# A change to a kernel

A Trainium2 kernel in raw Bass. Each change is traced through the code before it is run; then its result is given, and at the end why.

## The inputs

From the reference program:

~~~python
D_MODEL = 1024
BATCH = 1
SEQ = 512
DEPTH = 2
N_EVEN = (DEPTH + 1) // 2
N_ODD = DEPTH // 2
D_FF = 2816
POOL_WINDOWS = (2, 4, 8, 16)
POOL_GROUPS = len(POOL_WINDOWS)
POOL_DIM = D_MODEL // 2
POOL_GROUP_DIM = POOL_DIM // POOL_GROUPS
MLA_HEADS = 8
QK_NOPE_DIM = D_MODEL // 16
QK_ROPE_DIM = D_MODEL // 32
QK_HEAD_DIM = QK_NOPE_DIM + QK_ROPE_DIM
V_HEAD_DIM = D_MODEL // 16
Q_LORA_RANK = 3 * D_MODEL // 8
KV_LORA_RANK = D_MODEL // 4
ROPE_THETA = 10000.0
Q_BLOCK = 128
MIX_IN_EVEN = POOL_DIM + Q_LORA_RANK + KV_LORA_RANK + QK_ROPE_DIM
MIX_OUT_EVEN = POOL_DIM + MLA_HEADS * V_HEAD_DIM
CONV_DIM = D_MODEL
CONV_WIDTH = 3
NORM_EPS = 1e-6
DEPTH_2 = 1
MIX_WIDTH = D_MODEL
FNET_WIDTH = MIX_WIDTH // 2
FNET_GROUPS = 4
FNET_GROUP_DIM = FNET_WIDTH // FNET_GROUPS
HEAD_DIM = 64
N_Q_HEADS = (MIX_WIDTH - FNET_WIDTH) // HEAD_DIM
N_KV_HEADS = 2
GQA_GROUP = N_Q_HEADS // N_KV_HEADS
ATTN_WIDTH = N_Q_HEADS * HEAD_DIM
KV_WIDTH = N_KV_HEADS * HEAD_DIM
GRID_W = 64
def setup_inputs(seed=0):
    out = dict(first_inputs(seed))
    for name, value in second_inputs(seed + 1).items():
        if name != "x":
            out[name + "_2"] = value
    return out
def setup_inputs(seed=0):
    import zlib
    import numpy as np
    out = dict(_drawn_inputs(seed))
    spreads = {}
    factors = {'a_q_a_norm': 8.0,
     'a_kv_a_norm': 5.697,
     'a_q_head_norm': 8.0,
     'a_k_head_norm': 8.0,
     'ffn1_norm_2': 4.35,
     'mix_norm_2': 3.957,
     'fnet_b_2': 29.45,
     'q_norm_2': 8.0,
     'k_norm_2': 8.0,
     'ffn2_norm_2': 4.732}
    for name, (base, spread) in spreads.items():
        noise = np.random.default_rng([zlib.crc32(name.encode()), seed]).standard_normal(out[name].shape)
        drawn = base * np.exp(spread * noise) if base else spread * noise
        out[name] = __import__('jax').numpy.asarray(drawn.astype(out[name].dtype))
    for name, factor in factors.items():
        out[name] = (out[name] * factor).astype(out[name].dtype)
    return out
~~~

## The kernel

This version passes the check below. Parts that the changes do not touch are left out, as marked.

~~~python
from collections import namedtuple
from contextlib import ExitStack
import numpy as np
import concourse.bass as bass
from concourse import mybir
from concourse.alu_op_type import AluOpType as ALU
F = mybir.dt.float32
R = mybir.dt.float32r
ACT = mybir.ActivationFunctionType
AX = mybir.AxisListType.X
T = 512
D = 1024
KT = D // 128
# ... lines 14 to 20 left out
BLOCKED = 12
PLAIN_KS = (*range(BLOCKED), 20, 21)
# ... lines 23 to 39 left out
HERE = "here"
# ... lines 41 to 50 left out
class Waits:
    def __init__(self, e, counting):
        self.e, self.counting, self.seen = e, counting, {}
    def wait_ge(self, event, name):
        if name is HERE:
            value = event.n
        elif isinstance(name, int):
            value = name
        elif self.counting:
            value = event.value.get(name, 1)
        else:
            value = event.value[name]
        if value > self.seen.get(event, 0):
            self.seen[event] = value
            self.e.wait_ge(event.sem, value)
class Counting:
    def wait_ge(self, *a, **k):
        return self
# ... lines 69 to 74 left out
def rows_of(w, k0, k1, n0, n1):
    return w[k0:k1, n0:n1].rearrange("(k p) n -> p k n", p=min(128, k1 - k0))
def chunks(w, k0, k1, n0, n1, per=None):
# ... lines 78 to 80 left out
    for k in range(k0, k1, per * 128):
# ... lines 82 to 92 left out
def chunks_rest(wg, wu, parts):
    f = wg.shape[1]
    n = f - GROUPED
    return [([(0, (0, n), 0, rows_of(wg, k0, k1, GROUPED, f)), (0, (n, 2 * n), 0, rows_of(wu, k0, k1, GROUPED, f))],
             2 * n, (k1 - k0) // 128) for k0, k1 in parts]
def chunks_ffn(s, wg, wu, wd):
    got = chunks_rest(wg, wu, FIRST if s == 1 else REST)
    for n0 in range(0, GROUPED, 512):
        blocks = {}
        for kh in range(2):
            for name, w, k0 in (("B11", wg, 0), ("B12", wu, 0), ("B21", wg, 512), ("B22", wu, 512)):
                k = k0 + 256 * kh
                blocks[name, kh] = ([(0, (0, 512), 0, rows_of(w, k, k + 256, n0, n0 + 512))], 512, 2)
        got.append((s, n0 == 0, blocks))
    for t0, t1, per in DOWN:
        if t0 == 4:
            blocks = {}
            for kh in range(2):
                for name, k0, n0 in (("B11", 0, 0), ("B12", 0, 512), ("B21", 512, 0), ("B22", 512, 512)):
                    k = 128 * BLOCKED + k0 + 256 * kh
                    blocks[name, kh] = ([(0, (0, 512), 0, rows_of(wd, k, k + 256, n0, n0 + 512))], 512, 2)
            got.append((s, None, blocks))
        got += chunks(wd, 0, 128 * BLOCKED, 128 * t0, 128 * t1, per) + chunks(wd, GROUPED, wd.shape[0], 128 * t0, 128 * t1)
# ... lines 116 to 122 left out
def plan(stream):
# ... lines 124 to 138 left out
    for c in stream:
# ... lines 140 to 154 left out
        for name in UNITS:
            for kh in range(2):
                b11, b12, b21, b22 = (("raw", raw[b, kh]) for b in ("B11", "B12", "B21", "B22"))
                part = ("part", kh + (2 if first is None else 0))
                source, total = {
                    "t1": (b12, (b11, b12, None) if first is None or first and s in ADDED_FIRST else (b12, b11, ALU.add)), "t2": (part, (b22, b12, ALU.add)),
                    "t3": (b11, (part, b11, ALU.subtract)), "t4": (part, (b21, part, ALU.add if first and kh else None)),
# ... lines 162 to 170 left out
def weight_stream(a):
# ... lines 172 to 174 left out
    for n0, n1 in ((0, 256), (256, 512), (896, 1024), (1024, 1184), (512, 768), (768, 896)):
        got += chunks(wi, 0, D, n0, n1, 8 if n1 - n0 == 128 else 4)
# ... lines 177 to 183 left out
    for k0 in (0, 512):
        for n0 in range(256 if k0 == 0 else 0, D, 256):
            got += chunks(a["a_w_out"][0], k0, k0 + 512, n0, n0 + 256)
    for s, w, l in ((3, "ffn2", 0), (4, "ffn1", 1)):
        got += chunks_ffn(s, a[w + "_w_gate"][l], a[w + "_w_up"][l], a[w + "_w_down"][l])
    for m in range(KT):
        for part in (1, 2, 0):
            n0 = part * D + m * 128
            got += chunks(a["c_w_in"][0], 0, D, n0, n0 + 128, 8)
    got += chunks_down(a["c_w_out"][0], D)
    got += chunks_ffn(6, a["ffn2_w_gate"][1], a["ffn2_w_up"][1], a["ffn2_w_down"][1])
    got += chunks_ffn(7, a["ffn1_w_gate_2"], a["ffn1_w_up_2"], a["ffn1_w_down_2"])
    for n0, n1 in ((1024, 1280), (512, 1024), (0, 256), (256, 512)):
        got += chunks(a["w_in_2"], 0, D, n0, n1)
# ... lines 198 to 200 left out
    for k0 in (0, 512):
        for n0 in range(0, D, 256):
            got += chunks(a["w_out_2"], k0, k0 + 512, n0, n0 + 256)
    got += chunks_ffn(9, a["ffn2_w_gate_2"], a["ffn2_w_up_2"], a["ffn2_w_down_2"])
    return got
def build(nc, a, out):
    ctx = ExitStack()
    with ctx:
# ... lines 209 to 211 left out
        def sb(name, shape, dt):
# ... lines 213 to 215 left out
            return nc.alloc_sbuf_tensor_at(name, shape, dt, offset=at)
        mm, whi, act, wlo, dve, pool = (Event(sem(n)) for n in ("mm", "whi", "act", "wlo", "dve", "pool"))
# ... lines 218 to 221 left out
        turned_in = [Event(sem(f"turned_in{m}")) for m in range(6)]
        X = sb("X", [128, KT, T], F)
        Xh_at = -(-(place[0] - 128) // 256) * 256 + 128
        Xh = sb("Xh", [128, KT, T], R)
        Xl_at = -(-(place[0] - 128) // 256) * 256 + 128
        Xl = sb("Xl", [128, KT, T], R)
        raw = [sb(f"raw{i}", [128, CAP], F) for i in PLAIN]
        wh = [sb(f"wh{i}", [128, CAP], R) for i in PLAIN]
        wl = [sb(f"wl{i}", [128, CAP], R) for i in PLAIN]
# ... lines 231 to 234 left out
        identR = sb("identR", [128, 128], R)
        onesR = sb("onesR", [128, 128], R)
        maskR = sb("maskR", [128, 128], R)
# ... lines 238 to 241 left out
        sq_at = -(-(place[0] - 128) // 256) * 256 + 128
# ... lines 243 to 246 left out
        diag = sb("diag", [128, 2, T], R)
        r4h = sb("r4h", [128, 4], R)
        r4l = sb("r4l", [128, 4], R)
# ... lines 250 to 258 left out
            return par[:, c:c + n]
        ident = col("ident", 0, 128)
        loads, units, release, sums_before, sum_behind, adds, group_loads = plan(weight_stream(a))
        stage_at = -(-(stage_base - 128) // 256) * 256 + 128
        def at(name, shape, dt, offset):
            return nc.alloc_sbuf_tensor_at(name, shape, dt, offset=stage_at + offset)
        H = at("H", [128, 22, 4, 128], F, 0)
        Hrest = at("Hrest", [128, 4, 256], F, 20 * 2048)
        Qf = [at(f"Qf{j}", [128, 4, 256], F, 16384 + 4096 * j) for j in range(3)]
        Hl = at("Hl", [128, 22, T], R, 0)
        Sf = [at(f"Sf{j}", [128, 4, 256], F, 4096 * j) for j in range(4)]
        Sh = [at(f"Sh{j}", [128, 4, 256], R, 45056 + 8192 * j) for j in range(4)]
        Sl = [at(f"Sl{j}", [128, 4, 256], R, 49152 + 8192 * j) for j in range(4)]
        part = [at(f"part{j}", [128, CAP], F, 77824 + 4096 * j) for j in range(2)]
        part += [at("part2", [128, CAP], F, 90112), nc.alloc_sbuf_tensor_at("part3", [128, CAP], F, offset=acc_at)]
        totals = part
        Dh = [nc.alloc_sbuf_tensor_at(f"Dh{j}", [128, 4, 256], R, offset=Xh_at + 4096 * j) for j in range(4)]
        Df = [nc.alloc_sbuf_tensor_at(f"Df{j}", [128, 4, 256], F, offset=Xl_at + 4096 * j) for j in range(4)]
        Dl = [nc.alloc_sbuf_tensor_at(f"Dl{j}", [128, 4, 256], R, offset=Xl_at + 4096 * j) for j in range(4)]
        wh.append(at("wh3", [128, CAP], R, 86016))
        wl.append(at("wl3", [128, CAP], R, 90112))
        raw += [at(f"raw{i}", [128, CAP], F, 94208 + 4096 * (i - 3)) for i in range(3, N_RAW)]
        Hh0, Hh16, Hh20 = at("Hh0", [128, 16, T], R, 45056), at("Hh16", [128, 4, T], R, 77824), at("Hh20", [128, 2, T], R, 86016)
        fin = at("fin", [128, KT, T], F, 94208)
# ... lines 283 to 288 stand in the diff
        squares5 = at("squares5", [128, 4, 4, 128], F, 77824)
        squares4 = nc.alloc_sbuf_tensor_at("squares4", [128, 2, 4, 128], F, offset=acc_at)
        def squares(m):
            return {3: squares3, 4: squares4, 5: squares5}[m][:, :, :, :] if m > 2 else H[:, 4 * m + 8:4 * m + 12, :, :]
        def block_moves(s, m):
            spans = [slice(32 * i, 32 * i + 32) for i in range(4)]
            for j in spans:
                for i in spans:
                    if m != 4:
                        k = 4 * min(m, 4)
                        yield H[j, k:k + 4, :, i], squares(m)[i, :, :, j]
                    else:
                        whole = (FFN[s][0] - GROUPED - j.start + 127) // 128
                        yield H[j, 20:20 + whole, :, i], squares4[i, 0:whole, :, j]
        def move_of(k):
            return 4 if k >= 20 else 5 if k >= 16 else k // 4
        def Hh(k):
            return Hh0[:, k, :] if k < 16 else Hh16[:, k - 16, :] if k < 20 else Hh20[:, k - 20, :]
        def source_of(n):
            where, i = units[n].source
            return (raw[loads[i].slot] if where == "raw" else part[i])[:, 0:units[n].nk * units[n].width]
        def part_of(n, bufs):
            return bufs[units[n].slot][:, 0:units[n].nk * units[n].width]
# ... lines 312 to 314 left out
        aRB = sb("a_RB", [128, 10, T], R)
        aQT = [sb(f"a_QT{i}", [128, 2, T], R) for i in range(2)]
        aKT = [sb(f"a_KT{i}", [128, 2, T], R) for i in range(2)]
        aV = sb("a_V", [128, 4, 8, 2, 64], R)
# ... lines 319 to 339 left out
        Y = [sb(n, [128, KT, T], R) for n in ("c_Yh", "c_Yl")]
# ... lines 341 to 343 left out
        gRB = sb("g_RB", [128, 8, T], R)
        gKT = sb("g_KT", [128, 2, 2, T], R)
        gV = sb("g_V", [128, 4, 2, 2, 64], R)
        gABh, gABl = (sb(n, [128, 4, 4, 128], R) for n in ("g_ABh", "g_ABl"))
        gQS = sb("g_QS", [128, 8, T], R)
        gfold = [sb(f"g_fold{i}", [128, T + 2], F) for i in range(2)]
        gZ = [sb(n, [128, 4, 128], R) for n in ("g_Zh", "g_Zl")]
# ... lines 351 to 390 left out
        def turned(m, k):
# ... lines 392 to 431 left out
        def tensor_program(e, w):
# ... lines 433 to 504 left out
            def last_tile(s, half):
# ... lines 506 to 531 left out
                for part, (q0, q1) in enumerate(HALVES):
                    name = ("down", s, 7, part)
                    bank = take(LAST[part][0], name)
                    for i, k in enumerate(PLAIN_KS):
# ... lines 536 to 539 left out
                        if k == 21 and half:
                            mm2(bank[:, q0:q1], h[:, kk, :], l[:, kk, :], Hh(k)[:, q0:q1], True, name)
                        else:
                            mm3(bank[:, q0:q1], h[:, kk, :], l[:, kk, :], Hh(k)[:, q0:q1], Hl[:, k, q0:q1], k == 0, k == 21,
# ... lines 544 to 573 left out
                        ready(k + kk)
                        sl = slice(128 * t, 128 * t + 128)
                        names = [("rest", s, t)] if last else []
                        if (kk, t) == order[-1]:
                            names.append(("used", u))
                        mm3(into[t][:, 0:2 * n], Xh[:, k + kk, sl], Xl[:, k + kk, sl], h[:, kk, :], l[:, kk, :],
                            k + kk == 0, last, *names)
                    k += nk
                    if hooks:
                        hooks.pop(0)()
            def product(s, g, into, name, lh, ll, kh0, column, start, amid=nothing):
                for kh in range(2):
                    u, h, l, _ = chunk()
                    for kk in range(2):
                        k, end = kh0 + 2 * kh + kk, kh == 1 and kk == 1
                        for i in range(2):
                            sl = slice(column + 128 * i, column + 128 * i + 128)
                            names = [("used", u)] if kk and i else []
                            if end and i:
                                names.append((name, s, g))
                            mm3(into[:, i, :], lh[:, k, sl], ll[:, k, sl], h[:, kk, :], l[:, kk, :],
                                start and kh == 0 and kk == 0, end, *names, again=not start)
                    if kh == 0:
# ... lines 597 to 603 stand in the diff
                        return Hh(k0 + k)[:, q0:q0 + 256], Hl[:, k0 + k, q0:q0 + 256]
                    return parts
                def sums(j):
                    def parts(k):
                        w.wait_ge(act, ("Dh", s, j))
                        w.wait_ge(dve, ("Dl", s, j))
                        return Dh[j][:, k, :], Dl[j][:, k, :]
                    return parts
                def turned_product(p, name, parts, start=True):
                    into = take_pair(p, (name, s))
                    for kh in range(2):
                        u, h, l, _ = chunk()
                        for kk in range(2):
                            rh, rl = parts(2 * kh + kk)
                            for f in range(4):
                                fresh = start and f % 2 == 0 and kh == 0 and kk == 0
                                names = [("used", u)] if kk and f == 3 else []
                                if kh and kk and f == 3:
                                    names.append((name, s))
                                sl, q = slice(128 * f, 128 * f + 128), slice(256 * (f % 2), 256 * (f % 2) + 256)
                                o, again = into[:, f // 2, q], not fresh
                                e.matmul(o, l[:, kk, sl], rh, start=fresh, stop=True, skip_group_check=again)
                                e.matmul(o, h[:, kk, sl], rl, start=False, stop=True, skip_group_check=True)
# ... lines 627 to 638 stand in the diff
                rest(s)
                def made(j):
                    w.wait_ge(act, ("Sh", s, j))
                    w.wait_ge(dve, ("Sl", s, j))
                a, b, d, x = pairs_of(s)
                for g in range(5):
                    product(s, g, take_pair(a, ("A", s, g)), "A", Xh, Xl, 0, 0, True,
                            stats(s, stat_bank(s))[0] if g == 0 and s == 1 else nothing)
                    made(2)
                    product(s, g, take_pair(x, ("E", s, g)), "E", Sh[2], Sl[2], 0, 0, True)
                    made(1)
                    product(s, g, take_pair(b, ("B", s, g)), "B", Sh[1], Sl[1], 0, 0, True)
                    made(0)
                    product(s, g, take_pair(d, ("D", s, g)), "D", Sh[0], Sl[0], 0, 0, True)
                    product(s, g, take_pair(b, ("B2", s, g)), "B2", Xh, Xl, 4, 256, True)
                    product(s, g, take_pair(a, ("A2", s, g)), "A2", Xh, Xl, 4, 0, False)
                    made(3)
                    product(s, g, take_pair(x, ("E2", s, g)), "E2", Sh[3], Sl[3], 0, 0, False)
                mm.also(("xused", s))
                half = last_block(s) < 128
                for t0, t1, _ in DOWN if s < 9 else DOWN[0:-1]:
                    if t0 == 4:
                        blocked(s)
                    into = [take(down_bank(s, t), ("down", s, t)) for t in range(t0, t1)]
# ... lines 663 to 725 left out
            def attention(m, prepare, fill):
# ... lines 727 to 744 left out
                def output(h, part):
# ... lines 746 to 751 left out
                    w.wait_ge(act, ("turned", s, 4 * h + 1 + 2 * part))
                    w.wait_ge(dve, ("turned", s, 4 * h + 1 + 2 * part))
                    for j in js:
                        q0 = max(lo, 128 * j) if m.causal else lo
# ... lines 756 to 758 left out
                        e.matmul(bank[:, q0:hi], v, m.PTl[:, j, q0:hi], start=j == 0, stop=False)
                        i = e.matmul(bank[:, q0:hi], v, m.PTh[:, j, q0:hi], start=False, stop=j == js[-1])
# ... lines 761 to 816 left out
            def mixer_mla(s):
# ... lines 818 to 826 left out
                mm.also(("xused", s))
# ... lines 828 to 840 left out
                def latents(k0, kt, t):
                    sl = slice(t * 128, t * 128 + 128)
                    for k in range(k0, k0 + kt):
                        w.wait_ge(act, ("lat", s, k))
                        w.wait_ge(dve, ("lat", s, k))
                    return [(aRB[:, k, sl], aRB[:, 5 + k, sl]) for k in range(k0, k0 + kt)]
# ... lines 847 to 894 left out
            def mixer_conv(s):
# ... lines 896 to 900 left out
                mm.also(("xused", s))
# ... lines 902 to 905 left out
            def mixer_fnet(s):
                hooks = [nothing, *stats(s, 3, 4)]
                ready = x_ready(s)
                for blk, width in enumerate((256, 512)):
                    into = [4 * (1 - blk) + t for t in range(4)]
                    k0 = 0
                    while k0 < KT:
                        n, h, l, nk = chunk()
                        for t in range(4):
                            sl = slice(t * 128, t * 128 + 128)
                            if k0 == 0:
                                into[t] = take(into[t], ("tok", s, blk, t))
                            for k in range(nk):
                                kk = k0 + k
# ... lines 920 to 924 left out
                        k0 += nk
# ... lines 926 to 929 left out
                mm.also(("xused", s))
# ... lines 931 to 998 left out
        def scalar_program(e, w):
# ... lines 1000 to 1016 left out
            def use(chunks=1):
                for _ in range(chunks):
                    used[0] += 1
                    while split[0] < len(units) and split[0] - units[split[0]].ahead < used[0]:
                        high()
# ... lines 1022 to 1039 left out
            def copy(dst, src, *names, scale=1.0):
                e.activation(dst, src, ACT.Copy, scale=scale).then_inc(act.up(*names), 1)
# ... lines 1042 to 1053 left out
            def residual(s, kt, gain):
                for t0, t1, per in DOWN if s < 9 else DOWN[0:-1]:
                    if t0 > 0 or s == 5:
                        use(-(-kt // per))
                    for t in range(t0, t1):
                        if gain:
                            x_high(s, t, gain, "xused", s)
# ... lines 1061 to 1067 left out
            def hidden_high(s, k):
                rows = last_block(s) if k == 21 else 128
                w.wait_ge(mm, (("D", "B", "E", "E2", "E2", "E2")[k // 4], s, 4))
                w.wait_ge(turned_in[move_of(k)], ("turned", s, move_of(k)))
                if k == 8:
                    w.wait_ge(turned_in[3], ("turned", s, 3))
                copy(Hh(k)[0:rows, :], H[0:rows, k, :, :].rearrange("p t q -> p (t q)"), ("hh", s, k))
# ... lines 1075 to 1086 left out
            def ffn(s):
# ... lines 1088 to 1110 left out
                for g in range(5):
                    for u in range(14):
# ... lines 1113 to 1117 left out
                                w.wait_ge(mm, ("rest", s, t))
                                w.wait_ge(pool, ("r4", s))
                                e.activation(U2[:, t // 2, 256 * (t % 2):256 * (t % 2) + n], banks[rest_bank(s, t)][:, 0:n],
                                             ACT.Silu, scale=r4[s % 2][:, t:t + 1]).then_inc(act.up(("rest", s, t)), 1)
                        if u == 2 and g == 0:
                            w.wait_ge(dve, ("S3", s))
                            copy(Sh[0][:, :, :], Sf[0][:, :, :], ("Sh", s, 0))
                        if u == 3:
                            w.wait_ge(mm, ("A", s, g))
                            w.wait_ge(dve, ("gated", s, g))
                            copy(U2[:, :, :], pairs[pairs_of(s)[0]][:, :, :], ("U1", s, g), ("read", ("A", s, g)))
                        if u == 5 and g == 0:
                            w.wait_ge(dve, ("S4", s))
                            copy(Sh[3][:, :, :], Sf[3][:, :, :], ("Sh", s, 3))
                        if u == 10:
                            silu_late(s, g)
                        if u in (10, 11, 12) and g == 4:
                            for k in PLAIN_KS[2 * u - 20:2 * u - 18]:
                                hidden_high(s, k)
                if s == 1:
                    constants()
                for p in range(14):
                    if p in (0, 4, 8, 12):
# ... lines 1141 to 1159 stand in the diff
                        w.wait_ge(mm, ("dA", s))
                        copy(U2[:, :, :], pairs[pairs_of(s)[0]][:, :, :], ("dU1", s), ("read", ("dA", s)))
                for t in range(4):
                    use()
                    output(s, t, gain)
                for t0, t1, _ in DOWN[2:] if s < 9 else DOWN[2:-1]:
                    if t0 > 4:
                        use(3)
                    for t in range(t0, t1):
                        output(s, t, gain)
            def attention(m, prepare, fill):
                s = m.s
                def exponentials(k):
                    n, P = m.cols(k), m.P[k % len(m.P)]
                    w.wait_ge(dve, ("nb", s, k))
                    if k >= len(m.P):
                        w.wait_ge(mm, ("turn", s, k - len(m.P)))
                    elif not m.causal:
                        w.wait_ge(mm, ("kt", s, 1))
                        w.wait_ge(pool, ("tok", s, 1, 3))
                    e.activation(P[:, 0:n], banks[bank_of["score", s, k]][:, 0:n], ACT.Exp, **exp_args(m, k),
                                 accum_out=m.L[:, k:k + 1]).then_inc(act.up(("exp", s, k), ("read", ("score", s, k))), 1)
                def normalise(k):
# ... lines 1183 to 1188 left out
                def turned_high(k):
                    w.wait_ge(mm, ("turn", s, k))
                    w.wait_ge(mm, ("out", s, k // 4 - 1, k % 4 // 2) if k >= 4 else ("ahead", s))
                    copy(turned(m, k)[0], banks[bank_of["turn", s, k]][:, 0:m.cols(k)].rearrange("p (c q) -> p c q", q=128),
                         ("turned", s, k))
                def put(h):
                    rows, g = m.q_rows(h), 4 + h // 2
                    w.wait_ge(mm, ("out", s, h, 1))
                    w.wait_ge(mm, ("xused", s))
# ... lines 1198 to 1233 left out
            def mixer_mla(s):
# ... lines 1235 to 1267 left out
                w.wait_ge(act, HERE)
                e.activation(akrs[:, :, :], akrm[:, :, :], ACT.Square).then_inc(act.up(("krs", s)), 1)
                use()
                w.wait_ge(mm, ("xused", s))
# ... lines 1272 to 1333 left out
            def mixer_fnet(s):
# ... lines 1335 to 1384 left out
                w.wait_ge(mm, ("xused", s))
# ... lines 1386 to 1423 left out
            for part, (q0, q1) in enumerate(HALVES):
                w.wait_ge(dve, ("x", 9, 7, part))
                e.activation(fsq[:, q0:q1], X[:, 7, q0:q1], ACT.Square).then_inc(act.up(("fsq", part)), 1)
# ... lines 1427 to 1431 left out
        def vector_program(e, w):
# ... lines 1433 to 1437 left out
            def add(n):
# ... lines 1439 to 1444 left out
                w.wait_ge(dve, HERE)
                e.tensor_tensor(half_of(units[n].source), half_of(a), half_of(b), op).then_inc(dve.up(("t", n)), 1)
            def low():
# ... lines 1448 to 1456 left out
                e.tensor_tensor(part_of(n, wl), source_of(n), part_of(n, wh).bitcast(F), ALU.subtract).then_inc(
# ... lines 1458 to 1460 left out
            def use(chunks=1):
                for _ in range(chunks):
                    used[0] += 1
                    while split[0] < len(units) and split[0] - units[split[0]].ahead < used[0]:
                        low()
            def tt(dst, a, b, op, *names):
                e.tensor_tensor(dst, a, b, op).then_inc(dve.up(*names), 1)
# ... lines 1468 to 1474 left out
            def add_square(dst, *names):
# ... lines 1476 to 1478 left out
                w.wait_ge(dve, HERE)
# ... lines 1480 to 1486 left out
            def x_low(s, t, gain, *free):
# ... lines 1488 to 1490 left out
                stt(Xl[:, t, :], X[:, t, :], col(gain, t), Xh[:, t, :].bitcast(F), ALU.mult, ALU.subtract, ("xl", s, t))
# ... lines 1492 to 1500 left out
            def norm(s, b=6):
                variance(small[s % 2], b, D, ("stat", s), ("var", s))
# ... lines 1503 to 1505 left out
                for i, part in enumerate((r4h, r4l)):
                    w.wait_ge(dve, HERE)
                    tt(diag[:, i, :].rearrange("p (t q) -> p t q", t=4), bc(ident, 1, [128, 4, 128]),
                       bc(part[:, :].bitcast(F), 2, [128, 4, 128]), ALU.mult, ("diag", s))
                    if i == 0:
                        tt(r4l[:, :], r4[s % 2][:, :], r4h[:, :].bitcast(F), ALU.subtract)
# ... lines 1512 to 1520 left out
            def residual(s, tile_bank, kt, factor, gain):
                for t0, t1, per in DOWN if s < 9 else DOWN[0:-1]:
                    if t0 > 0 or s == 5:
                        use(-(-kt // per))
                    for t in range(t0, t1):
# ... lines 1526 to 1528 left out
                        if gain:
                            x_low(s, t, gain, "xused", s)
                        x_square(s, t)
            def hidden_low(s, k):
                rows = last_block(s) if k == 21 else 128
                dst = Hl[:, k, :] if rows == 128 else Hh(k)[rows:2 * rows, :]
                w.wait_ge(act, ("hh", s, k))
                tt(dst, H[0:rows, k, :, :].rearrange("p t q -> p (t q)"), Hh(k)[0:rows, :].bitcast(F), ALU.subtract,
                   ("hl", s, k))
            def turn_squares(s, m, *ks):
# ... lines 1539 to 1541 left out
                for k in ks:
                    e.transpose(squares(m)[:, k, :, :], H[:, 4 * min(m, 4) + k, :, :]).then_inc(dve.up(("squares", s, m)), 1)
# ... lines 1544 to 1548 left out
            def gate(s, g, first):
                for i in range(2):
                    t = first + i
                    h = H[:, 4 * g:4 * g + 4, t, :]
# ... lines 1553 to 1563 left out
            def last_sum(s, g):
                x = pairs[pairs_of(s)[3]]
                w.wait_ge(mm, ("E2", s, g))
                tt(hidden(g, 0), blocks(x), blocks(U2), ALU.subtract, ("C12", s, g), ("read", ("E2", s, g)))
            def hidden(g, first):
                return H[:, 4 * g:4 * g + 4, first:first + 2, :].rearrange("p k t f -> p t k f")
            def blocks(ap):
                return ap[:, :, :].rearrange("p t (k f) -> p t k f", k=4)
            def ffn(s):
# ... lines 1573 to 1580 left out
                tt(Sf[2][:, :, :], Qf[1][:, :, :], Sf[2][:, :, :], ALU.subtract, ("S1", s))
                use()
                w.wait_ge(act, ("Sh", s, 2))
                tt(Sl[2][:, :, :], Sf[2][:, :, :], Sh[2][:, :, :].bitcast(F), ALU.subtract, ("Sl", s, 2))
                w.wait_ge(dve, ("S1", s))
                w.wait_ge(act, ("first half", s))
                tt(Sf[1][:, :, :], Qf[0][:, :, :], Sf[2][:, :, :], ALU.subtract, ("N2", s))
                for t in late_squares(s):
                    x_square(s - 1, t)
                if s not in SUMMED_LATE:
                    variance(small[s % 2], stat_bank(s), D, ("stat", s), ("var", s))
                use()
                w.wait_ge(act, ("Sh", s, 1))
                tt(Sl[1][:, :, :], Sf[1][:, :, :], Sh[1][:, :, :].bitcast(F), ALU.subtract, ("Sl", s, 1))
                use()
                if s in SUMMED_LATE:
                    variance(small[s % 2], stat_bank(s), D, ("stat", s), ("var", s))
                a, b, d, x = (pairs[p] for p in pairs_of(s))
                for g in range(5):
                    for u in range(14):
                        if u == 1 and g > 0:
                            gate(s, g - 1, 0)
                        if u == (5 if g == 0 else 6):
                            w.wait_ge(act, ("U1", s, g))
                            w.wait_ge(mm, ("B", s, g))
                            tt(U2[:, :, :], U2[:, :, :], b[:, :, :], ALU.subtract, ("U2", s, g), ("read", ("B", s, g)))
                        if u == 8:
                            w.wait_ge(mm, ("D", s, g))
                            w.wait_ge(dve, ("U2", s, g))
                            tt(U3[:, :, :], d[:, :, :], U2[:, :, :], ALU.add, ("U3", s, g), ("read", ("D", s, g)))
                            w.wait_ge(mm, ("E", s, g))
                            w.wait_ge(dve, ("U3", s, g))
                            for m in {2: (0,), 3: (1,), 4: (2,)}.get(g, ()):
                                w.wait_ge(turned_in[m], ("turned", s, m))
                            tt(hidden(g, 2), blocks(x), blocks(U3), ALU.subtract, ("C22", s, g), ("read", ("E", s, g)))
# ... lines 1616 to 1620 left out
                        use()
                        if u == 0 and g == 0:
                            gate_rest(s, f - GROUPED, (0, 1, 2, 3))
                        if u == 1 and g == 0:
                            tt(Sf[0][:, :, :], Qf[0][:, :, :], Qf[1][:, :, :], ALU.subtract, ("S3", s))
                        if u == 2 and g == 0:
                            w.wait_ge(act, ("Sh", s, 0))
                            tt(Sl[0][:, :, :], Sf[0][:, :, :], Sh[0][:, :, :].bitcast(F), ALU.subtract, ("Sl", s, 0))
                        if u == 3 and g == 0:
                            w.wait_ge(act, ("other half", s))
                            w.wait_ge(dve, ("N2", s))
                            tt(Sf[3][:, :, :], Qf[2][:, :, :], Sf[1][:, :, :], ALU.subtract, ("S4", s))
                        if u == 5 and g == 0:
                            w.wait_ge(act, ("Sh", s, 3))
                            tt(Sl[3][:, :, :], Sf[3][:, :, :], Sh[3][:, :, :].bitcast(F), ALU.subtract, ("Sl", s, 3))
                        if u in (2, 3) and 0 < g < 4:
                            turn_squares(s, g - 1, 2 * u - 4, 2 * u - 3)
                        if u in (4, 5) and g == 4:
                            turn_squares(s, 3, 2 * u - 8, 2 * u - 7)
                        if u == 0 and g == 1:
                            turn_rest_squares(s, f - GROUPED)
                        if u == 11:
                            gate(s, g, 2)
# ... lines 1644 to 1649 stand in the diff
                        gate(s, 4, 0)
                    if p in (0, 4, 8, 12):
                        use()
                    for k in PLAIN_KS[CONVERTED[p]:CONVERTED[p + 1]]:
# ... lines 1654 to 1667 stand in the diff
                        ("read", ("down", s, t)))
                def output(t):
                    if gain:
                        x_low(s, t, gain, "dused", s)
                    x_square(s, t)
                def onto(f0, q0, source, factor, *names):
# ... lines 1674 to 1699 stand in the diff
                for u in range(14):
                    if u == 6:
                        w.wait_ge(act, ("dU1", s))
                        w.wait_ge(mm, ("dB", s))
                        tt(U2[:, :, :], U2[:, :, :], b[:, :, :], ALU.subtract, ("dU2", s), ("read", ("dB", s)))
                    if u == 8:
                        w.wait_ge(mm, ("dD", s))
                        w.wait_ge(dve, ("dU2", s))
                        tt(U3[:, :, :], d[:, :, :], U2[:, :, :], ALU.add, ("dU3", s), ("read", ("dD", s)))
                        w.wait_ge(mm, ("dE", s))
                        onto(4, 256, x, 0.5, ("read", ("dE", s)))
                    if u == 9:
                        onto(4, 256, U3, -0.5)
                        onto(0, 256, U3, 0.5)
                    if u == 10:
                        w.wait_ge(mm, ("dB2", s))
                        onto(0, 256, b, 0.5, ("read", ("dB2", s)))
                    if u == 11:
                        onto(4, 0, U2, -0.5)
                    use()
                w.wait_ge(mm, ("dA2", s))
                onto(0, 0, a, 0.5, ("read", ("dA2", s)), *(("x", s, t) for t in range(4)))
                w.wait_ge(mm, ("dE2", s))
# ... lines 1723 to 1732 left out
            def attention(m, prepare, fill, scales):
# ... lines 1734 to 1738 left out
                def bias(k):
                    scales(k)
                    w.wait_ge(dve, HERE)
                    ts(m.nb[:, k:k + 1], m.mx[:, k:k + 1], asc[:, k % 4, k // 4:k // 4 + 1], None, ALU.mult, None, ("nb", s, k))
                def turned_low(k):
                    dh, dl = turned(m, k)
                    w.wait_ge(act, ("turned", s, k))
                    tt(dl, banks[bank_of["turn", s, k]][:, 0:m.cols(k)].rearrange("p (c q) -> p c q", q=128), dh.bitcast(F),
                       ALU.subtract, ("turned", s, k), ("read", ("turn", s, k)))
                def put(h):
# ... lines 1749 to 1751 left out
                    tt(low, bank[0:64, :], Xh[rows, g, :].bitcast(F), ALU.subtract)
                    w.wait_ge(dve, HERE)
# ... lines 1754 to 1800 left out
            def mixer_mla(s):
# ... lines 1802 to 1820 left out
                def pooling():
                    for g in range(4):
                        u, ends = ups[g], [aT1, aT2]
                        src = u
                        for k in range(g + 1):
# ... lines 1826 to 1828 left out
                            w.wait_ge(dve, HERE)
# ... lines 1830 to 1833 left out
                        w.wait_ge(dve, HERE)
                        tt(dst[:, 16:32], src[:, 16:32], col("inv", 16 * g, 16), ALU.mult)
                        w.wait_ge(dve, HERE)
                        tt(dst[:, 16:32], dst[:, 16:32], u[:, 16:32], ALU.subtract)
                        stt(dst[:, 32:528], src[:, 32:528], 1.0 / (2 << g), u[:, 32:528], ALU.mult, ALU.subtract,
# ... lines 1839 to 1843 left out
                        tt(buf[:, 1, :], dst[:, 16:528], buf[:, 0, :].bitcast(F), ALU.subtract, ("pooled", s, g))
# ... lines 1845 to 1849 left out
                def latent(n, b):
# ... lines 1851 to 1858 left out
                    w.wait_ge(dve, HERE)
                    stt(aRB[:, 5 + n, :], z[:, :], g, aRB[:, n, :].bitcast(F), ALU.mult, ALU.subtract, ("lat", s, n))
# ... lines 1861 to 1898 left out
                for g in range(4):
                    w.wait_ge(act, ("ch", s, g))
                    stt(Xl[:, g, :], banks[g][:, :], col("pscale", g), Xh[:, g, :].bitcast(F), ALU.mult, ALU.subtract,
# ... lines 1902 to 1908 left out
                for c in range(2):
                    use()
                    hs = slice(4 * c, 4 * c + 4)
                    for t in range(4):
# ... lines 1913 to 1915 left out
                        stt(aV[:, t, hs, 1, :], v4[:, :, 64:128], ar4[1][:, t:t + 1], aV[:, t, hs, 0, :].bitcast(F), ALU.mult,
                            ALU.subtract, ("v", s, t), ("read", ("kv", s, c, t)))
                    w.wait_ge(dve, HERE)
                    tt(avk[:, :, hs], assk[:, :, hs], bc(assr[:, :], 2, [128, 4, 4]), ALU.add)
                    w.wait_ge(dve, HERE)
# ... lines 1921 to 1929 left out
                def queries(g):
                    h0, nh = QGROUPS[g]
                    hs = slice(h0, h0 + nh)
                    for t in range(4):
# ... lines 1934 to 1939 left out
                        if t == 3:
                            w.wait_ge(dve, HERE)
                            tt(avq[:, :, hs], assq[:, :, hs], bc(ar2q[:, :], 2, [128, 4, nh]), ALU.mult)
                            w.wait_ge(dve, HERE)
# ... lines 1944 to 1959 left out
                def prepare(k):
# ... lines 1961 to 1965 left out
                    if which == 0:
                        tt(buf[0:96, 1, :], bank[0:96, :], buf[0:96, 0, :].bitcast(F), ALU.subtract, ("q", s, h),
                           ("read", ("qt", s, h)))
                    else:
                        stt(buf[0:96, 1, :], bank[0:96, :], agcol[0:96, 0:1], buf[0:96, 0, :].bitcast(F), ALU.mult,
                            ALU.subtract, ("k", s, h), ("read", ("kt", s, h)))
# ... lines 1972 to 1978 left out
            def mixer_conv(s):
                begin(s)
                r = rb[s % 2][:, :]
                for m in range(KT):
# ... lines 1983 to 1997 left out
                    w.wait_ge(dve, HERE)
                    tt(u[:, 2:], u[:, 2:], h[:, :], ALU.mult)
                    w.wait_ge(dve, HERE)
                    ts(y[:, :], u[:, 0:T], c0, None, ALU.mult, None)
                    w.wait_ge(dve, HERE)
                    stt(y[:, :], u[:, 1:T + 1], c1, y[:, :], ALU.mult, ALU.add)
                    w.wait_ge(dve, HERE)
# ... lines 2005 to 2007 left out
                    w.wait_ge(dve, HERE)
                    tt(y[:, :], g[:, :], y[:, :], ALU.mult, ("y", s, m))
                    w.wait_ge(act, ("yh", s, m))
                    w.wait_ge(dve, HERE)
                    tt(Y[1][:, m, :], y[:, :], Y[0][:, m, :].bitcast(F), ALU.subtract, ("yl", s, m))
                residual(s, lambda t: (6 + t) % 8 if t < 6 else t - 2, KT, 1.0, "ffn2_1")
            def mixer_fnet(s):
# ... lines 2015 to 2037 left out
                for blk in range(2):
                    if blk:
                        use(4)
                    for t in range(4):
                        bank, product = banks[4 * (1 - blk) + t], ("tok", s, blk, t)
                        if blk == 0:
# ... lines 2044 to 2046 left out
                            stt(gV[:, t, :, 1, :], v2, r1[:, t:t + 1], gV[:, t, :, 0, :].bitcast(F), ALU.mult, ALU.subtract,
# ... lines 2048 to 2058 left out
                    if blk == 0:
                        w.wait_ge(dve, HERE)
# ... lines 2061 to 2064 left out
                w.wait_ge(dve, HERE)
                tt(gvq[:, :, :], gssq[:, :, :], bc(gr2[:, :], 2, [128, 4, 8]), ALU.mult)
                w.wait_ge(dve, HERE)
                ts(gvq[:, :, :], gvq[:, :, :], 1.0 / 64, EPS, ALU.mult, ALU.add, ("vq", s))
                ts(gr8[:, :], r1[:, :], 0.125, None, ALU.mult, None)
                def minus(dst, src, hi, act_name, product, *names):
                    w.wait_ge(act, act_name)
                    tt(dst, src, hi.bitcast(F), ALU.subtract, ("read", product), *names)
                w.wait_ge(act, ("rb", s))
                def fold(g):
# ... lines 2075 to 2082 left out
                    w.wait_ge(dve, HERE)
                    tt(half[:, 0:256], Z[:, 0:256], Z[:, 512:256:-1], ALU.add)
                    tt(half[:, 256:512], Z[:, 0:256], Z[:, 512:256:-1], ALU.subtract, ("fold", s, g))
                def folded_low(g):
# ... lines 2087 to 2089 left out
                    tt(gRB[:, 4 + g, :], gP[g][:, :], gRB[:, g, :].bitcast(F), ALU.subtract)
                    tt(gZ[1][:, g, 0:1], gfold[g % 2][:, 256:257], gZ[0][:, g, 0:1].bitcast(F), ALU.subtract, ("u", s, g))
# ... lines 2092 to 2132 left out
                def mixed_low(g):
                    w.wait_ge(act, ("ch", s, g))
                    stt(Xl[:, g, :], banks[bank_of["mixed", s, g]][:, :], col("fb", g), Xh[:, g, :].bitcast(F), ALU.add,
                        ALU.subtract, ("cl", s, g), ("read", ("mixed", s, g)))
# ... lines 2137 to 2155 left out
            for t in range(KT):
                w.wait_ge(x_in[t], 16)
                w.wait_ge(act, ("xh", 0, t))
                stt(Xl[:, t, :], X[:, t, :], gain0[:, t:t + 1], Xh[:, t, :].bitcast(F), ALU.mult, ALU.subtract,
# ... lines 2160 to 2171 left out
            def last_norm(part):
                w.wait_ge(mm, ("stat", 10, part))
                ts(small[part][:, 0:2], banks[LAST[part][1]][:, 0:2], 1.0 / D, EPS, ALU.mult, ALU.add, ("var", 10, part))
# ... lines 2175 to 2192 left out
        def gpsimd_program(e, w):
# ... lines 2194 to 2196 left out
            def tt(dst, a, b, op, *names):
                e.tensor_tensor(dst, a, b, op).then_inc(pool.up(*names), 1)
# ... lines 2199 to 2299 left out
            def mixer_fnet(s):
# ... lines 2301 to 2313 left out
                for blk in range(2):
# ... lines 2315 to 2320 left out
                    if blk == 0:
                        inverse_root(grk[:, :, :], gvk[:, :, :], [4, 2], ("rk", s), ("vk", s))
                        w.wait_ge(dve, ("rk", s))
                        w.wait_ge(pool, HERE)
# ... lines 2325 to 2342 left out
        def sync_program(e, w):
            for event in (*raw_in, *x_in, *turned_in, par_in, gain_in, out_in):
                event.n = 0
            def fetch(n):
# ... lines 2347 to 2353 left out
                for row, (c0, c1), k0, src in moves:
                    dst = raw[r][row:row + src.shape[0], 0:nk * width].rearrange("p (k n) -> p k n", n=width)
                    e.dma_start(dst[:, k0:k0 + src.shape[1], c0:c1], src).then_inc(raw_in[r].sem, 16)
                    raw_in[r].n += 16
                raw_in[r].also(("w", n))
            def moves(s, m):
                w.wait_ge(dve, ("squares", s, m))
                for dst, src in block_moves(s, m):
                    e.dma_start(dst, src).then_inc(turned_in[m].sem, 16)
                    turned_in[m].n += 16
                    turned_in[m].also(("turned", s, m))
# ... lines 2365 to 2397 left out
            for part, (q0, q1) in enumerate(HALVES):
                for t in ((0, 2, 4, 6), (2, 0, 4, 6))[part]:
                    w.wait_ge(pool if t == 0 and part == 1 else dve, ("fin", t + 1, part))
                    e.dma_start(out[t * 128:(t + 2) * 128, q0:q1].rearrange("(k p) n -> p k n", p=128),
                                fin[:, t:t + 2, q0:q1]).then_inc(out_in.sem, 16)
# ... lines 2403 to 2452 left out
def kernel(**inputs):
    import concourse.bacc as _bacc
    from concourse.bass_utils import run_bass_kernel_spmd as _run
    x = {k: np.asarray(v) for k, v in inputs.items()}
# ... lines 2457 to 2487 left out
    out = nc.dram_tensor("out_0", (D, T), F, kind="ExternalOutput").ap()
# ... lines 2489 to 2491 left out
~~~

## The check

Each version is built for the chip and then run in the instruction-level simulator with its race detector on. The run must end, and the outputs must be finite and agree with the reference within bounds. A version can fail by a data race, a semaphore race, a deadlock, NaN or inf, wrong values, a read of memory that it has not written, or a refusal by the build. The simulator fills memory that was never written with NaN and refuses most reads of bytes that still belong to an earlier tile.

## Change 1, to the kernel above

~~~diff
--- before.py
+++ after.py
@@ -283,6 +283,7 @@
         fsq = at("fsq", [128, T], F, 94208 + 16384)
         fdiag = [b[:, 0:T // 2] for b in sq]
         U1 = nc.alloc_sbuf_tensor_at("U1", [128, 2, T], F, offset=sq_at)
+        Al = nc.alloc_sbuf_tensor_at("Al", [128, 4, 256], R, offset=sq_at)
         U2 = nc.alloc_sbuf_tensor_at("U2", [128, 2, T], F, offset=rb_at)
         U3 = nc.alloc_sbuf_tensor_at("U3", [128, 2, T], F, offset=diag_at)
         squares3 = at("squares3", [128, 4, 4, 128], F, 45056 + 16384)
@@ -597,7 +598,12 @@
                         amid()
             def blocked(s):
                 a, b, d, x = pairs_of(s)
-                def inputs(k0, q0):
+                def upper(k):
+                    w.wait_ge(act, ("Ah", s))
+                    w.wait_ge(dve, ("Al", s))
+                    return Hh0[:, BLOCKED + k, 0:256], Al[:, k, :]
+                def lower(q0):
+                    k0 = BLOCKED + 4
                     def parts(k):
                         w.wait_ge(act, ("hh", s, k0 + k))
                         w.wait_ge(dve, ("hl", s, k0 + k))
@@ -627,12 +633,12 @@
                                 i = e.matmul(o, h[:, kk, sl], rh, start=False, stop=True, skip_group_check=True)
                                 if names:
                                     i.then_inc(mm.up(*names), 1)
-                turned_product(a, "dA", inputs(BLOCKED, 0))
+                turned_product(a, "dA", upper)
                 turned_product(x, "dE", sums(2))
                 turned_product(b, "dB", sums(1))
                 turned_product(d, "dD", sums(0))
-                turned_product(b, "dB2", inputs(BLOCKED + 4, 256))
-                turned_product(a, "dA2", inputs(BLOCKED + 4, 0), False)
+                turned_product(b, "dB2", lower(256))
+                turned_product(a, "dA2", lower(0), False)
                 turned_product(x, "dE2", sums(3), False)
                 mm.also(("dused", s))
             def ffn(s):
@@ -1141,19 +1147,24 @@
                         use()
                     for k in PLAIN_KS[CONVERTED[p]:CONVERTED[p + 1]]:
                         hidden_high(s, k)
+                    if p == 8:
+                        w.wait_ge(mm, ("E2", s, 4))
+                        w.wait_ge(turned_in[3], ("turned", s, 3))
+                        copy(Hh0[:, BLOCKED:BLOCKED + 4, 0:256],
+                             H[:, BLOCKED:BLOCKED + 4, 0:2, :].rearrange("p k t q -> p k (t q)"), ("Ah", s))
+                w.wait_ge(dve, ("D", s, 0))
+                copy(Dh[0][:, :, :], Df[0][:, :, :], ("Dh", s, 0))
                 w.wait_ge(dve, ("h", s, 4))
                 use()
                 for j in (2, 1):
                     w.wait_ge(dve, ("D", s, j))
                     copy(Dh[j][:, :, :], Df[j][:, :, :], ("Dh", s, j))
                 use()
-                for j in (0, 3):
-                    w.wait_ge(dve, ("D", s, j))
-                    copy(Dh[j][:, :, :], Df[j][:, :, :], ("Dh", s, j))
-                for k0 in (BLOCKED, BLOCKED + 4):
-                    use()
-                    for k in range(k0, k0 + 4):
-                        hidden_high(s, k)
+                w.wait_ge(dve, ("D", s, 3))
+                copy(Dh[3][:, :, :], Df[3][:, :, :], ("Dh", s, 3))
+                use(2)
+                for k in range(BLOCKED + 4, BLOCKED + 8):
+                    hidden_high(s, k)
                 for u in range(14):
                     use()
                     if u == 3:
@@ -1644,6 +1655,14 @@
                         if u in (11, 12, 13) and g == 4:
                             for k in PLAIN_KS[2 * u - 22:2 * u - 20]:
                                 hidden_low(s, k)
+                def inputs(k0, q0):
+                    return H[:, k0:k0 + 4, :, :].rearrange("p k t q -> p k (t q)")[:, :, q0:q0 + 256]
+                def difference(j, x, y):
+                    w.wait_ge(dve, HERE)
+                    tt(Df[j][:, :, :], x, y, ALU.subtract, ("D", s, j))
+                def difference_low(j):
+                    w.wait_ge(act, ("Dh", s, j))
+                    tt(Dl[j][:, :, :], Df[j][:, :, :], Dh[j][:, :, :].bitcast(F), ALU.subtract, ("Dl", s, j))
                 for p in range(14):
                     if p == 0:
                         last_sum(s, 4)
@@ -1654,14 +1673,14 @@
                         hidden_low(s, k)
                     if p < 2:
                         turn_squares(s, 5, 2 * p, 2 * p + 1)
-                def inputs(k0, q0):
-                    return H[:, k0:k0 + 4, :, :].rearrange("p k t q -> p k (t q)")[:, :, q0:q0 + 256]
-                def difference(j, x, y):
-                    w.wait_ge(dve, HERE)
-                    tt(Df[j][:, :, :], x, y, ALU.subtract, ("D", s, j))
-                def difference_low(j):
-                    w.wait_ge(act, ("Dh", s, j))
-                    tt(Dl[j][:, :, :], Df[j][:, :, :], Dh[j][:, :, :].bitcast(F), ALU.subtract, ("Dl", s, j))
+                    if p == 9:
+                        w.wait_ge(act, ("Ah", s))
+                        w.wait_ge(turned_in[3], ("turned", s, 3))
+                        tt(Al[:, :, :], inputs(BLOCKED, 0), Hh0[:, BLOCKED:BLOCKED + 4, 0:256].bitcast(F), ALU.subtract, ("Al", s))
+                    if p == 11:
+                        w.wait_ge(mm, ("xused", s))
+                        difference(0, inputs(BLOCKED, 0), inputs(BLOCKED, 256))
+                difference_low(0)
                 def add_down(t):
                     w.wait_ge(mm, ("down", s, t))
                     stt(X[:, t, :], banks[down_bank(s, t)][:, :], 0.5, X[:, t, :], ALU.mult, ALU.add, ("x", s, t),
@@ -1674,26 +1693,20 @@
                     view = X[:, f0:f0 + 4, q0:q0 + 256]
                     w.wait_ge(dve, HERE)
                     stt(view, source[:, :, :].rearrange("p b (f q) -> p (b f) q", f=2), factor, view, ALU.mult, ALU.add, *names)
-                for m in (3, 5):
-                    w.wait_ge(turned_in[m], ("turned", s, m))
-                w.wait_ge(mm, ("xused", s))
+                w.wait_ge(turned_in[5], ("turned", s, 5))
                 difference(2, inputs(BLOCKED, 256), inputs(BLOCKED + 4, 256))
                 difference(1, inputs(BLOCKED, 0), Df[2][:, :, :])
                 for t in range(2):
                     add_down(t)
                 use()
-                difference(0, inputs(BLOCKED, 0), inputs(BLOCKED, 256))
                 difference(3, inputs(BLOCKED + 4, 0), Df[1][:, :, :])
                 use()
-                for j, k0 in ((2, BLOCKED), (1, BLOCKED + 2)):
-                    difference_low(j)
-                    for k in (k0, k0 + 1):
-                        hidden_low(s, k)
-                use()
-                for j, k0 in ((0, BLOCKED + 4), (3, BLOCKED + 6)):
-                    difference_low(j)
-                    for k in (k0, k0 + 1):
-                        hidden_low(s, k)
+                difference_low(2)
+                difference_low(1)
+                use()
+                difference_low(3)
+                for k in range(BLOCKED + 4, BLOCKED + 8):
+                    hidden_low(s, k)
                 use()
                 for t in range(2, 4):
                     add_down(t)
~~~

### Trace

**1. Hunks.**
- `Al`: [128,4,256] R at `sq_at`, 4096 B per partition, the bytes of `U1`.
- PE `blocked`: `inputs` becomes `upper(k)` (Hh0 rows 12..15, columns 0:256, plus `Al`) and `lower(q0)` (rows 16..19).
- ACT: at p == 8 a strided copy to Hh0 under `("Ah", s)`; the Dh[0] copy moves ahead of the `h` wait; `hidden_high` for 12..15 is gone; uses are regrouped.
- DVE: the helpers move up; `Al` at p == 9; `difference(0)` at p == 11 behind `xused`; `difference_low(0)` after the loop; the `turned 3` and `xused` waits after the loop are gone; `hidden_low` for 12..15 is gone.

**2. Shapes and operands.** Row stride in Hh0 is 2048 B. The copy destination is [128,4,256] with steps 512 and 1. Its source `H[:, 12:16, 0:2, :]` merges (t q) with steps 128 and 1, giving 256 columns. The `Al` subtract takes [128,4,256] three times, all in SBUF from partition 0, with output R, like the other low parts. PE asks for k = 2*kh+kk = 0..3, so `Hh0[:, 12+k, 0:256]` and `Al[:, k, :]` match what was written. Columns 0:256 are what `inputs(BLOCKED, 0)` formerly delivered, so the product is the same.

**3. Does anyone still need columns 256:512 of Hh rows 12..15, or Hl 12..15?** `last_tile` iterates `PLAIN_KS`, which is 0..11, 20, 21. In `blocked`, dA used q0 = 0 of 12..15, while dB2 and dA2 use 16..19. The sums use Dh and Dl. No printed reader remains for the dropped halves.

**4. Bytes under the Ah copy.** Hh0 starts at 45056; rows 12..15 cover 69632..77824. Sh[3] is at 45056+24576 = 69632 and Sl[3] at 73728, so the copy falls on both. Their last reader is product E2 of g = 4. ACT runs `w.wait_ge(mm, ("E2", s, 4))` first, and Skill: TensorE says matmuls complete in program order, so the event covers the earlier groups' reads too. `squares3` occupies 61440..69632 and ends just below. The source H rows 12..15 are filled by the DMA moves of m = 3, and ACT waits on `turned_in[3]`. Both hazards are covered.

**5. Is H 12..15 intact for all later readers?** Hl shares H's bytes. Formerly `hidden_low(12..15)` overwrote these rows, which forced the differences first. Now `Al` lies elsewhere, and no printed write reaches the rows after move 3. Plain rows 0..11, 20 and 21 are disjoint. `difference(0)`, `difference(2)` and `difference(1)` therefore all read the full hidden values.

**6. The `sq_at` bytes.** Tenants are U1, the sq buffers and fdiag. Could `Al` at p == 9 overwrite a live U1? `gate(s, 4, 0)` stands in the p == 0 branch on the same DVE stream, before `turn_squares(s, 5, ...)` at p < 2, which needs its rows. That is the last gate of this FFN, and a VectorE wait on its completion separates the two: `turn_squares(s, 5, ...)` waits for `("h", s, 4)`. The bodies of `gate` and `silu_late` are left out, so their precise U1 operands cannot be confirmed.

On the other side, the next square on these bytes comes from `output(t)` with `x_square`. For tiles 0..3, `("x", s, t)` is raised only by the `onto` after `w.wait_ge(mm, ("dA2", s))`. PE completes dA before dA2, so `Al` has been read by then. The blocked dU copies use U2 and U3, at rb_at and diag_at. `add_down` does no square. No printed overlap is live.

**7. Al's inputs.** DVE waits `("Ah", s)` and `turned 3` before the subtract. PE's `upper` waits on both `Ah` and `Al`, each with one increment under its name. The write and reads are ordered.

**8. The early difference 0.** Df[0] lies on Xl's first 4096 B and Dh[0] on Xh's. PE's last reads of Xh and Xl in the FFN precede `mm.also(("xused", s))`. DVE waits for that at p == 11; ACT waits for `("D", s, 0)`, which follows it. The later Df writes on DVE stand behind the same wait, so the removed post-loop wait is covered, as is `turned 3` by p == 9. `turned 5` is kept.

Dl[0] overwrites Df[0] in place: `difference_low(0)` first waits for `("Dh", s, 0)`, ACT's read. Does a later difference need Df[0]? Difference 1 reads Df[2], difference 3 reads Df[1]; neither does. Low 2 comes after difference 1, and low 1 after difference 3. The in-place order holds.

**9. Removed ACT waits.** `hidden_high(12..15)` carried E2 and turned 3; both stand at p == 8 now. Rows 16..19 have their own E2 and `turned_in[5]` waits in `hidden_high`.

**10. Use counts.** ACT after the loop: before 1+1+1+1, now 1+1+2, so four. DVE: `use` after add_down, after difference 3, after lows 2 and 1, and after the hidden lows: four again. Weight units stay aligned.

**11. Can the streams lock?** ACT at p == 8 needs E2 of g = 4, whose weights were split in the g loop, and turned 3, squared at u = 4, 5. DVE at p == 9 needs Ah, with only ACT work up to p == 9 ahead of it. DVE at p == 11 needs xused, met before any down product. ACT's Dh[0] follows its p == 12 use and waits on DVE p == 11; DVE's p == 12 low waits on ACT's p == 12 high, which precedes Dh[0]. No loop.

After the loop, DVE does low 0, differences 2 and 1, use, difference 3, use, low 2, low 1, use, low 3, hidden lows, use. ACT does Dh0, use, Dh2, Dh1, use, Dh3, two uses, hh16..19. Dh3 needs difference 3, before DVE's second use. Suspicion: hh16 now follows ACT's fourth use while DVE's hl16 precedes DVE's fourth. That relation is the old one too, since ACT formerly also took its fourth use before rows 16..19. Between uses three and four the only change is that hh12..15 no longer sit there. PE needs rows 16..19 first at dB2, after dA, dE, dB and dD, whereas these four uses belong to the second plain column group. No new cycle appears.

**12. Balance.** The riskiest access is the `Al` write onto `sq_at`; it is bounded by the wait for `("h", s, 4)` of `gate(s, 4, 0)` before it and by the `dA2` wait before the next squares. The Ah copy is closed by the E2 wait. Some users of `sq_at` are unseen, leaving a residual risk of a race. The forecast is that the kernel passes.

Verdict before the run: it passes the check (chance of passing: 85 in 100).

### Result

The version passed the check. It also gave the right result on a Trainium2 chip.

## Why change 1 passed

A near version read memory that it had not written, or went out of bounds:

~~~text
RuntimeError: Attempt to read data for sbuf tensor H_83 (id: 40) accessed memory that's potentially conflicting with
  - Hl_88 (line 264, 
~~~

From that version to this one (the hunks that bear on the fault; one other is left out):

~~~diff
--- before.py
+++ after.py
@@ -284,4 +284,5 @@
         fdiag = [b[:, 0:T // 2] for b in sq]
         U1 = nc.alloc_sbuf_tensor_at("U1", [128, 2, T], F, offset=sq_at)
+        Al = nc.alloc_sbuf_tensor_at("Al", [128, 4, 256], R, offset=sq_at)
         U2 = nc.alloc_sbuf_tensor_at("U2", [128, 2, T], F, offset=rb_at)
         U3 = nc.alloc_sbuf_tensor_at("U3", [128, 2, T], F, offset=diag_at)
@@ -598,5 +599,10 @@
             def blocked(s):
                 a, b, d, x = pairs_of(s)
-                def inputs(k0, q0):
+                def upper(k):
+                    w.wait_ge(act, ("Ah", s))
+                    w.wait_ge(dve, ("Al", s))
+                    return Hh0[:, BLOCKED + k, 0:256], Al[:, k, :]
+                def lower(q0):
+                    k0 = BLOCKED + 4
                     def parts(k):
                         w.wait_ge(act, ("hh", s, k0 + k))
@@ -1143,6 +1149,8 @@
                         hidden_high(s, k)
                     if p == 8:
-                        for k in range(BLOCKED, BLOCKED + 4):
-                            hidden_high(s, k)
+                        w.wait_ge(mm, ("E2", s, 4))
+                        w.wait_ge(turned_in[3], ("turned", s, 3))
+                        copy(Hh0[:, BLOCKED:BLOCKED + 4, 0:256],
+                             H[:, BLOCKED:BLOCKED + 4, 0:2, :].rearrange("p k t q -> p k (t q)"), ("Ah", s))
                 w.wait_ge(dve, ("D", s, 0))
                 copy(Dh[0][:, :, :], Df[0][:, :, :], ("Dh", s, 0))
@@ -1666,9 +1674,9 @@
                     if p < 2:
                         turn_squares(s, 5, 2 * p, 2 * p + 1)
-                    if p in (9, 10):
-                        for k in (2 * p - 18, 2 * p - 17):
-                            hidden_low(s, BLOCKED + k)
+                    if p == 9:
+                        w.wait_ge(act, ("Ah", s))
+                        w.wait_ge(turned_in[3], ("turned", s, 3))
+                        tt(Al[:, :, :], inputs(BLOCKED, 0), Hh0[:, BLOCKED:BLOCKED + 4, 0:256].bitcast(F), ALU.subtract, ("Al", s))
                     if p == 11:
-                        w.wait_ge(turned_in[3], ("turned", s, 3))
                         w.wait_ge(mm, ("xused", s))
                         difference(0, inputs(BLOCKED, 0), inputs(BLOCKED, 256))
~~~

The riskiest demand is that H rows 12 to 15 stay full fp32 values until the differences have read them. `H` and `Hl` both start at stage offset 0 with 2048 B per row, so rows 12 to 15 of either tensor cover 24576 to 32768.

The near version called `hidden_low(s, BLOCKED + k)` at p 9 and 10, which writes `Hl[:, k, :]` over those rows. At p == 11, `difference(0, inputs(BLOCKED, 0), inputs(BLOCKED, 256))` read them through `H`. The message names exactly that overlap: a read of `H` against `Hl`. The reading instruction is likely this difference, since the message is cut short.

Here the low part goes to `Al` at `sq_at`, by `tt(Al[:, :, :], inputs(BLOCKED, 0), ...)`, and `upper` hands PE `Al[:, k, :]`. H rows 12 to 15 are only read, so differences 0, 2 and 1 find them whole. Only columns 0:256 are needed, because the other half enters through the differences.

The new high copy writes the first 1024 B of each 2048 B row between 69632 and 77824, which lie in `Sh[3]` and `Sl[3]`, and waits for `("E2", s, 4)`. `Al` shares bytes with `U1`; `gate(s, 4, 0)` runs earlier on the same engine, and `turn_squares(s, 5, ...)` waits for its `("h", s, 4)` before `Al` is written. The rule against reading bytes under another tensor's data comes from the message; the overlap comes from the code.

The trace in hindsight. The forecast was right. Step 5 decided it: it saw that `Hl` shares H's bytes, that the old low parts forced the differences first, and that `Al` lifts this. Step 11 says of Ah "with only ACT work up to p == 9 ahead of it"; the copy stands in p == 8, so the work ahead ends within p == 8, and the conclusion holds. Its "these four uses belong to the second plain column group" rests on `DOWN`, which is left out. Step 6 is wrong that `("x", s, t)` is raised only by the `onto` after dA2: `add_down(t)` raises the same name earlier for tiles 0..3, and which raise a wait takes depends on the `Event` class, which is left out. Step 6 also rests partly on the unprinted bodies of `gate` and `silu_late`; the pass settles the doubt about `sq_at` for the checked schedule. The byte ranges in step 4 and the four uses per engine in step 10 recount correctly.

To carry over. When low parts are stored over the full values they come from, and a later read of the full values is moved or the low part is made earlier, check that every such read precedes the overwrite or that the low part has bytes of its own, and who else uses those bytes.
